# Hybrid layer of stick-breaking attention and gated depthwise convolution with layer norms

A Trainium2 kernel in Tile, and a series of changes to it. Each change is traced through the code, then its result is given.

The kernel handles 2048 tokens in two halves. Each half normalises the tokens into the transposed hi/lo tiles `xh` and `xl`, then `phase_a` walks eight head pairs over ticks (m, j) of 256 queries by 256 keys. At tick i it transposes that tick's scanned weights (`turn`), computes the scores of tick i + 2 (`scores`), fills TensorE with projection, gate and convolution jobs through `Feed`, and accumulates value differences (`weigh`). TensorE keeps code order under `tc.manual_schedule`, while Tile places the other engines' work and its semaphores; tags with one to six slots decide when a tile can be written. `phase_b` normalises the convolution output and applies both gated output projections, and `phase_c` applies the last projection, the residual and the post norm.

## The inputs

The reference program's inputs, by name, type and shape:

~~~text
x: float32 [1, 2048, 1024]
meta_tokens: float32 [16, 1024]
emb_ln_g: float32 [1024]
emb_ln_b: float32 [1024]
w_in: float32 [1, 1024, 9216]
dw_w: float32 [1, 31, 1024]
dw_b: float32 [1, 1024]
conv_ln_g: float32 [1, 1024]
conv_ln_b: float32 [1, 1024]
w_attn_out: float32 [1, 1024, 1024]
w_conv_out: float32 [1, 1024, 1024]
w_out: float32 [1, 1024, 1024]
post_ln_g: float32 [1, 1024]
post_ln_b: float32 [1, 1024]
~~~

## The kernel

This version passes the check below.

~~~python
from contextlib import ExitStack, contextmanager
import numpy as np
import concourse.bacc as bacc
import concourse.bass as bass
import concourse.tile as tile
from concourse import mybir
from concourse._compat import with_exitstack
from concourse.bass_utils import run_bass_kernel_spmd
from concourse.masks import make_identity
F32 = mybir.dt.float32
F32R = mybir.dt.float32r
AF = mybir.ActivationFunctionType
ALU = mybir.AluOpType
PSUM = bass.MemoryType.PSUM
DRAM = bass.MemoryType.DRAM
P = 128
D = 1024
KC = D // P
SEQ = 2048
META = 16
HALF = 1024
HD = 64
NPAIR = 8
TAPS = 31
EPS = 1e-5
ALPHA = 2.0 ** 0.25
HIGH = 4000
LOW = 4000
SCALE = HD ** -0.5
XW = 1056
KM = 32 - META
FW = 1120
@with_exitstack
def tile_stickbreak_hybrid(ctx: ExitStack, tc: tile.TileContext, t, out: bass.AP):
    nc = tc.nc
    const = ctx.enter_context(tc.tile_pool(name="const", bufs=1))
    dram = ctx.enter_context(tc.tile_pool(name="dram", bufs=1, space=DRAM))
    wp = ctx.enter_context(tc.tile_pool(name="wp", bufs=2))
    xp = ctx.enter_context(tc.tile_pool(name="xp", bufs=1))
    sgp = ctx.enter_context(tc.tile_pool(name="sgp", bufs=2))
    psp = ctx.enter_context(tc.tile_pool(name="psp", bufs=2, space=PSUM))
    def bank(tag, bufs):
        return psp.tile([P, 512], F32, tag=tag, bufs=bufs, name="ps_" + tag)
    xn_d = dram.tile([SEQ, D], F32, name="xn_d")
    k_d = dram.tile([NPAIR, 2, P, META + HALF], F32R, name="k_d")
    dv_d = dram.tile([NPAIR, P, D], F32, name="dv_d")
    vm_d = dram.tile([NPAIR, P, 4 * HD], F32, name="vm_d")
    og_d = dram.tile([D, SEQ], F32, name="og_d")
    c_d = dram.tile([D, SEQ], F32, name="c_d")
    zc_d = dram.tile([D, SEQ], F32, name="zc_d")
    ga_d = dram.tile([D, SEQ], F32, name="ga_d")
    gc_d = dram.tile([D, SEQ], F32, name="gc_d")
    h_d = dram.tile([D, SEQ], F32, name="h_d")
    ident = const.tile([P, P], F32, name="ident")
    make_identity(nc, ident)
    ones = const.tile([P, P], F32, name="ones")
    nc.vector.memset(ones, 1.0 / D)
    dww = const.tile([P, KC, 32], F32, name="dww")[:, :, 0:TAPS]
    vec = const.tile([P, 4, KC], F32, name="vec")[:, 0:3, :]
    tail = const.tile([P, KC, 32], F32, name="tail")[:, :, 0:TAPS - 1]
    vlast = const.tile([P, 32], F32, name="vlast")[:, 0:NPAIR]
    @contextmanager
    def background():
        tc.cur_priority += LOW
        yield
        tc.cur_priority -= LOW
    def newton_rstd(pool, n, var, shape, eng=None):
        eng = eng or nc.vector
        ve = pool.tile(shape, F32, tag=n + "_v", name=n + "_v", bufs=1)
        nc.vector.tensor_scalar(ve, var, EPS, None, ALU.add)
        r = pool.tile(shape, F32, tag=n + "_r", name=n + "_r", bufs=1)
        nc.scalar.activation(r, ve, AF.Sqrt)
        nc.vector.reciprocal(r, r)
        q = pool.tile(shape, F32, tag=n + "_q", name=n + "_q", bufs=1)
        eng.tensor_tensor(q, r, r, ALU.mult)
        eng.tensor_tensor(q, q, ve, ALU.mult)
        nc.vector.tensor_scalar(q, q, -0.5, 1.5, ALU.mult, ALU.add)
        eng.tensor_tensor(r, r, q, ALU.mult)
        return r
    def row_stats(pool, xt, n):
        st = pool.tile([P, 2, 6], F32, tag="st", name="st", bufs=2)
        for g in range(2):
            nc.vector.bn_stats(st[0:n, g, :], xt[0:n, g * 512:(g + 1) * 512])
        mv = pool.tile([P, 2], F32, tag="mv", name="mv", bufs=2)
        nc.vector.bn_aggr(mv[0:n], st[0:n])
        ve = pool.tile([P, 1], F32, tag="rs_v", name="rs_v", bufs=2)
        nc.vector.tensor_scalar(ve[0:n], mv[0:n, 1:2], EPS, None, ALU.add)
        r = pool.tile([P, 1], F32, tag="rs_r", name="rs_r", bufs=2)
        nc.scalar.activation(r[0:n], ve[0:n], AF.Sqrt)
        nc.vector.reciprocal(r[0:n], r[0:n])
        q = pool.tile([P, 1], F32, tag="rs_q", name="rs_q", bufs=2)
        nc.vector.scalar_tensor_tensor(q[0:n], r[0:n], r[0:n], ve[0:n], ALU.mult, ALU.mult)
        nc.vector.tensor_scalar(q[0:n], q[0:n], -0.5, 1.5, ALU.mult, ALU.add)
        nc.vector.tensor_tensor(r[0:n], r[0:n], q[0:n], ALU.mult)
        return mv, r
    def norm_apply(dst, src, mv, r, g, b, n=P, cols=slice(0, D)):
        nc.vector.scalar_tensor_tensor(dst[0:n, cols], src[0:n, cols], mv[0:n, 0:1], g[0:n, cols],
                                       ALU.subtract, ALU.mult)
        nc.vector.scalar_tensor_tensor(dst[0:n, cols], dst[0:n, cols], r[0:n], b[0:n, cols],
                                       ALU.mult, ALU.add)
    def bcast(pool, src, name):
        b = pool.tile([P, D], F32, tag=name, name=name, bufs=1)
        nc.sync.dma_start(out=b, in_=src.rearrange("(o d) -> o d", o=1).broadcast_to([P, D]))
        return b
    kept = {}
    def split_w(key, src, shape=(KC, P), pool=None, bufs=2):
        wh = (pool or wp).tile([P, *shape], F32R, tag="wh", name="wh", bufs=bufs)
        wl = (pool or wp).tile([P, *shape], F32R, tag="wl", name="wl", bufs=bufs)
        if key in kept:
            for i, x in enumerate((wh, wl)):
                nc.sync.dma_start(out=x.bitcast(F32), in_=kept[key][i])
            return wh, wl
        raw = wp.tile([P, *shape], F32, tag="raw", name="raw")
        nc.sync.dma_start(out=raw, in_=src)
        nc.scalar.copy(wh, raw)
        nc.vector.tensor_tensor(wl, raw, wh.bitcast(F32), ALU.subtract)
        kept[key] = dram.tile([2, P, *shape], F32, name="kept_" + "_".join(map(str, key)))
        for i, x in enumerate((wh, wl)):
            nc.sync.dma_start(out=kept[key][i], in_=x.bitcast(F32))
        return wh, wl
    w_in = t["w_in"][0].rearrange("(k p) c -> p k c", p=P)
    def w_chunk(seg, i, **kw):
        c = seg * D + i * P
        return split_w(("in", seg, i), w_in[:, :, c:c + P], **kw)
    def mm3_steps(ps, w, xh, xl, c0, n):
        wh, wl = w
        for k in range(KC):
            xhk, xlk = xh[:, k, c0:c0 + n], xl[:, k, c0:c0 + n]
            nc.tensor.matmul(ps, wh[:, k, :], xhk, start=(k == 0), stop=False)
            nc.tensor.matmul(ps, wh[:, k, :], xlk, start=False, stop=False)
            nc.tensor.matmul(ps, wl[:, k, :], xhk, start=False, stop=(k == KC - 1))
            yield 3 * n
    def mm3(*a):
        for _ in mm3_steps(*a):
            pass
    def setup():
        with tc.tile_pool(name="setup", bufs=1) as sp:
            rows = sp.tile([TAPS, D], F32, name="rows")
            nc.sync.dma_start(out=rows, in_=t["dw_w"][0])
            vrow = sp.tile([3 * KC, P], F32, name="vrow")
            for i, n in enumerate(("dw_b", "conv_ln_g", "conv_ln_b")):
                nc.sync.dma_start(out=vrow[i * KC:(i + 1) * KC, :],
                                  in_=t[n].rearrange("o (k p) -> (o k) p", p=P))
            tp = bank("aT", 2)
            for k in range(KC):
                nc.tensor.transpose(tp[:, k * 32:k * 32 + TAPS], rows[:, k * P:(k + 1) * P], ident[0:TAPS, 0:TAPS])
            nc.vector.tensor_copy(dww, tp[:, 0:KC * 32].rearrange("p (k c) -> p k c", c=32)[:, :, 0:TAPS])
            tp = bank("aT", 2)
            nc.tensor.transpose(tp[:, 0:3 * KC], vrow, ident[0:3 * KC, 0:3 * KC])
            nc.vector.tensor_copy(vec, tp[:, 0:3 * KC].rearrange("p (a k) -> p a k", k=KC))
    def alloc_x(width):
        return [xp.tile([P, KC * XW], F32R, tag=n, name=n)[:, 0:KC * width].rearrange("p (k c) -> p k c", c=width)
                for n in ("xh", "xl")]
    def load_gb(g, b):
        for dst, src in ((g, t["emb_ln_g"]), (b, t["emb_ln_b"])):
            nc.sync.dma_start(out=dst, in_=src.rearrange("(o d) -> o d", o=1).broadcast_to([P, D]))
    def build_tile(pool, g, b, xh, xl, src, n, col, dst, xbufs, first=False):
        xt = pool.tile([P, D], F32, tag="bx", name="bx", bufs=xbufs)
        for q in range(2 if first else 1):
            c = slice(q * 512, (q + 1) * 512) if first else slice(0, D)
            nc.sync.dma_start(out=xt[0:n, c], in_=src[:, c])
        if first:
            load_gb(g, b)
        mv, r = row_stats(pool, xt, n)
        xn = xt
        norm_apply(xn, xt, mv, r, g, b, n)
        if dst is not None:
            nc.sync.dma_start(out=dst, in_=xn[0:n])
        for q in range(2):
            tp = bank("aT", 2)
            for k in range(4):
                nc.tensor.transpose(tp[:, k * n:(k + 1) * n],
                                    xn[0:n, (4 * q + k) * P:(4 * q + k + 1) * P], ident[0:n, 0:n])
            tv = tp[:, 0:4 * n].rearrange("p (k c) -> p k c", c=n)
            hi = xh[:, 4 * q:4 * q + 4, col:col + n]
            nc.scalar.copy(hi, tv)
            nc.vector.tensor_tensor(xl[:, 4 * q:4 * q + 4, col:col + n], tv, hi.bitcast(F32), ALU.subtract)
    def build(pool, hf, xh, xl, xbufs=3):
        g, b = (pool.tile([P, D], F32, tag=n, name=n, bufs=1) for n in ("eg", "eb"))
        for i in range(HALF // P):
            r0 = hf * HALF + i * P
            if i == 0 and hf == 1:
                load_gb(g, b)
            build_tile(pool, g, b, xh, xl, t["x"][0, r0:r0 + P, :], P, i * P, xn_d[r0:r0 + P, :], xbufs,
                       hf == 0 and i == 0)
        if hf == 0:
            build_tile(pool, g, b, xh, xl, t["meta_tokens"], META, HALF, None, xbufs)
    def gate_evac(ps, i, c0, n, kind):
        sg = sgp.tile([P, 512], F32, tag="sg", name="sg")
        nc.scalar.activation(sg[:, 0:n], ps, AF.Sigmoid)
        if kind == "zc":
            nc.vector.tensor_tensor(sg[:, 0:n], ps, sg[:, 0:n], ALU.mult)
        dst = {"zc": zc_d, "ga": ga_d, "gc": gc_d}[kind]
        nc.sync.dma_start(out=dst[i * P:(i + 1) * P, c0:c0 + n], in_=sg[:, 0:n])
    SEG = {"zc": 6, "ga": 7, "gc": 8}
    def gates(hf, xh, xl, items, n=512):
        for (kind, i) in items:
            w = w_chunk(SEG[kind], i)
            for c in range(0, HALF, n):
                ps = bank("mm", 2)[:, 0:n]
                mm3(ps, w, xh, xl, c, n)
                gate_evac(ps, i, hf * HALF + c, n, kind)
    def first_gates(pool, xh, xl, items, n=256):
        ws = [w_chunk(SEG[kind], i, pool=pool, bufs=len(items)) for kind, i in items]
        for c in range(0, HALF, n):
            for (kind, i), w in zip(items, ws):
                ps = bank("mm", 2)[:, 0:n]
                mm3(ps, w, xh, xl, c, n)
                gate_evac(ps, i, c, n, kind)
    def phase_a(hf, xh, xl, gate_items):
        off = META if hf == 0 else 0
        if hf == 0:
            kchunks = [(0, 352, [(0, 352, META)]), (352, 352, [(0, 352, META + 352)]),
                       (704, 336, [(0, 320, META + 704), (320, META, 0)])]
        else:
            kchunks = [(c, 512, [(0, 512, c)]) for c in (0, 512)]
        halves = [(c, 512, [(0, 512, c)]) for c in (0, 512)]
        ticks = [(m, j) for m in range(4 * hf, 4 * hf + 4) for j in range(m, -1, -1)]
        T = len(ticks)
        last0 = max(i for i, (m, j) in enumerate(ticks) if m < 4 * hf + 2)
        lasthi = max(i for i, (m, j) in enumerate(ticks) if j >= 4 * hf)
        VO = 32
        with tc.tile_pool(name=f"pa{hf}", bufs=1) as pa, tc.manual_schedule(engines={mybir.EngineType.PE}):
            d1 = pa.tile([P, FW], F32, name="d1")
            nc.gpsimd.memset(d1, 0.0)
            if hf == 0:
                vms = [pa.tile([P, 4, HD], F32, name=f"vm{i}") for i in range(2)]
                for x in vms:
                    nc.gpsimd.memset(x, 0.0)
            own = [slice(h * HD, (h + 1) * HD) for h in range(2)]
            oth = own[::-1]
            pairs = [{} for _ in range(NPAIR)]
            class Job:
                def __init__(self, seg, i, chunks, begin, evac, first=0):
                    self.seg, self.i, self.chunks, self.begin, self.evac, self.first = seg, i, chunks, begin, evac, first
                    self.cost = 3 * KC * sum(n for _, n, _ in chunks)
                    self.w = None
                def load(self):
                    if self.w is None:
                        self.w = w_chunk(self.seg, self.i)
                def steps(self):
                    st = self.begin() if self.begin else None
                    for (c, n, parts) in self.chunks:
                        ps = bank("mm", 2)[:, 0:n]
                        for cost in mm3_steps(ps, self.w, xh, xl, c, n):
                            yield cost
                        self.evac(st, ps, c, n, parts)
            def turn_v(p):
                dT = pairs[p]["dT"]
                dv = pa.tile([P, 8, P], F32, tag="dv1", name="dv1", bufs=2 - hf)
                for e in range(2):
                    tp = bank("aT", 2)
                    for b in range(4):
                        c = VO + (4 * e + b) * P
                        nc.tensor.transpose(tp[:, b * P:(b + 1) * P], dT[:, c:c + P], ident)
                    nc.scalar.copy(dv[:, 4 * e:4 * e + 4, :], tp.rearrange("p (b c) -> p b c", c=P))
                pairs[p]["dv"] = [dv]
                if hf == 0:
                    nc.sync.dma_start(out=dv_d[p], in_=dv)
            def turn_vm(p):
                tp = bank("aT", 2)
                nc.tensor.transpose(tp[0:META, 0:P], pairs[p]["dT"][:, VO - META:VO], ident)
                vm = vms[p % 2]
                for s in range(4):
                    nc.scalar.copy(vm[32 * s:32 * s + META, s, :], tp[0:META, own[s // 2]])
                pairs[p]["vm"] = vm
                nc.sync.dma_start(out=vm_d[p], in_=vm)
            def job_v(p):
                def begin():
                    vT = pa.tile([P, VO + HALF], F32, tag="vT", name="vT", bufs=1)
                    if hf == 0:
                        nc.gpsimd.memset(vT[:, VO - META - 1:VO - META], 0.0)
                    else:
                        nc.gpsimd.tensor_copy(vT[:, VO - 1:VO], vlast[:, p:p + 1])
                    return vT
                def evac(vT, ps, c, n, parts):
                    for (p0, l, d0) in parts:
                        d0 += VO - off
                        nc.scalar.copy(vT[:, d0:d0 + l], ps[:, p0:p0 + l])
                    if c + n < HALF:
                        return
                    if hf == 0:
                        nc.gpsimd.tensor_copy(vlast[:, p:p + 1], vT[:, VO + HALF - 1:VO + HALF])
                    vL = pa.tile([P, 32], F32, tag="vL", name="vL", bufs=2)[:, 0:8]
                    nc.scalar.copy(vL, vT[:, VO + P - 1:VO + HALF:P])
                    dT = pa.tile([P, VO + HALF], F32, tag="dT", name="dT", bufs=1)
                    a = VO - off
                    nc.vector.tensor_tensor(dT[:, a:], vT[:, a - 1:VO + HALF - 1], vT[:, a:], ALU.subtract)
                    pairs[p]["dT"], pairs[p]["vL"] = dT, vL
                return Job(2, p, kchunks, begin, evac)
            def job_k(p):
                def begin():
                    ka = [pa.tile([P, 32 + HALF], F32R, tag=f"ka{h}", name=f"ka{h}", bufs=2)[:, KM:] for h in range(2)]
                    ks = ka
                    if hf == 1:
                        for h in range(2):
                            nc.gpsimd.dma_start(out=ka[h], in_=k_d[p, h])
                        ks = [pa.tile([P, HALF], F32R, tag=f"kb{h}", name=f"kb{h}", bufs=2) for h in range(2)]
                    pairs[p]["k"] = (ka, ks)
                    return ks
                def evac(ks, ps, c, n, parts):
                    for (p0, l, d0) in parts:
                        for h in range(2):
                            nc.scalar.copy(ks[h][own[h], d0:d0 + l], ps[own[h], p0:p0 + l])
                        for h in range(2):
                            nc.vector.tensor_tensor(ks[h][oth[h], d0:d0 + l], ps[own[h], p0:p0 + l],
                                                    ks[h][own[h], d0:d0 + l].bitcast(F32), ALU.subtract)
                    if hf == 0 and c + n >= HALF:
                        for h in range(2):
                            nc.sync.dma_start(out=k_d[p, h].bitcast(F32), in_=ks[h].bitcast(F32))
                return Job(1, p, kchunks, begin, evac)
            def job_q(p, ci, first=0):
                def begin():
                    qs = [[pa.tile([P, 512], F32R, tag=f"q{h}{s}{ci}", name=f"q{h}{s}{ci}") for s in range(2)]
                          for h in range(2)]
                    pairs[p][f"q{ci}"] = qs
                    return qs
                def evac(qs, ps, c, n, parts):
                    for h in range(2):
                        for d in (own[h], oth[h]):
                            nc.scalar.copy(qs[h][0][d], ps[own[h]])
                    for h in range(2):
                        nc.vector.tensor_tensor(qs[h][1][own[h]], ps[own[h]], qs[h][0][own[h]].bitcast(F32),
                                                ALU.subtract)
                        nc.gpsimd.tensor_copy(qs[h][1][oth[h]], qs[h][1][own[h]].bitcast(F32))
                return Job(0, p, halves[ci:ci + 1], begin, evac, first)
            def job_z(p):
                def evac(st, ps, c, n, parts):
                    sg = sgp.tile([P, 512], F32, tag="sg", name="sg")
                    nc.scalar.activation(sg, ps, AF.Sigmoid)
                    z = pa.tile([P, 512], F32, tag="za", name="za", bufs=4)
                    nc.vector.tensor_tensor(z, ps, sg, ALU.mult)
                    pairs[p].setdefault("z", []).append(z)
                return Job(3, p, halves, None, evac)
            def job_g(kind, i):
                def evac(st, ps, c, n, parts):
                    gate_evac(ps, i, hf * HALF + c, n, kind)
                return Job(SEG[kind], i, halves, None, evac)
            def jobs_conv(i):
                pad = TAPS - 1 - off
                us = []
                def begin():
                    u = pa.tile([P, 32 + HALF], F32, tag="u", name="u", bufs=2 - hf)[:, 0:TAPS - 1 + HALF]
                    if hf == 0:
                        nc.gpsimd.memset(u[:, 0:pad], 0.0)
                    else:
                        nc.gpsimd.tensor_copy(u[:, 0:pad], tail[:, i, :])
                    us.append(u)
                def evac_g(st, ps, c, n, parts):
                    for (p0, l, d0) in parts:
                        nc.scalar.activation(us[0][:, pad + d0:pad + d0 + l], ps[:, p0:p0 + l], AF.Sigmoid)
                def evac_u(st, ps, c, n, parts):
                    u = us[0]
                    for (p0, l, d0) in parts:
                        d = u[:, pad + d0:pad + d0 + l]
                        nc.vector.tensor_tensor(d, ps[:, p0:p0 + l], d, ALU.mult)
                    if c + n < HALF:
                        return
                    if hf == 0:
                        nc.gpsimd.tensor_copy(tail[:, i, :], u[:, HALF:HALF + TAPS - 1])
                    acc = pa.tile([P, HALF], F32, tag="acc", name="acc", bufs=2 - hf)
                    with background():
                        w = HALF // 2
                        for e in range(2):
                            x = e * w
                            a = acc[:, x:x + w]
                            nc.vector.tensor_scalar(a, u[:, x:x + w], dww[:, i, 0:1], vec[:, 0, i:i + 1],
                                                    ALU.mult, ALU.add)
                            for k in range(1, TAPS):
                                nc.vector.scalar_tensor_tensor(a, u[:, x + k:x + k + w], dww[:, i, k:k + 1], a,
                                                               ALU.mult, ALU.add)
                        nc.sync.dma_start(out=c_d[i * P:(i + 1) * P, hf * HALF:(hf + 1) * HALF], in_=acc)
                return [Job(5, i, kchunks, begin, evac_g), Job(4, i, kchunks, None, evac_u)]
            live = {}
            def scores(p, i):
                m, j = ticks[i]
                diag, low = j == m, j == 0
                m0 = META if low else 0
                nk = 256 + m0
                ka, kb = pairs[p]["k"]
                kp = kb if j // 4 == hf else ka
                qs = pairs[p][f"q{(m - 4 * hf) // 2}"]
                ks0 = META + 256 * j - m0 if j < 4 else 256 * (j - 4)
                f = pa.tile([P, FW], F32, tag="f", name="f", bufs=3)
                f = f[:, 0:4 * (nk + 1)].rearrange("p (s c) -> p s c", s=4)
                live[p, i] = f
                for h in range(2):
                    z = None
                    for q in range(2):
                        if low and h + q == 2:
                            yield
                        if low or q == 0:
                            z = bank("z", 3)
                        z0 = 0 if low else q * 256
                        tq = (2 * m + q) % 4
                        tk = slice(tq * P, (tq + 1) * P)
                        for s in range(2):
                            nc.tensor.matmul(z[:, z0:z0 + nk], qs[h][s][:, tk], kp[h][:, ks0:ks0 + nk],
                                             start=(s == 0), stop=(s == 1))
                        if low:
                            nc.scalar.activation(f[:, 2 * h + q, 0:nk], z[:, 0:nk], AF.Sigmoid, scale=-SCALE)
                    if not low:
                        zv = z.rearrange("p (q c) -> p q c", q=2)
                        nc.scalar.activation(f[:, 2 * h:2 * h + 2, 0:nk], zv, AF.Sigmoid, scale=-SCALE)
                nc.gpsimd.memset(f[:, :, nk:nk + 1], 0.0)
                if diag:
                    xv = f[:, :, m0:m0 + 256].rearrange("p (h q) c -> p h q c", h=2)
                    nc.gpsimd.affine_select(out=xv, in_=xv, pattern=[[0, 2], [P, 2], [-1, 256]],
                                            compare_op=ALU.is_gt, fill=1.0, base=0,
                                            channel_multiplier=1)
                dn = d1[:, 0:4 * (nk + 1)].rearrange("p (s c) -> p s c", s=4)
                if diag:
                    nc.vector.memset(dn[:, :, nk:nk + 1], 1.0)
                else:
                    if low:
                        nc.vector.memset(d1[:, 0:4 * 257].rearrange("p (s c) -> p s c", s=4)[:, :, 256:257], 0.0)
                    nc.vector.tensor_copy(dn[:, :, nk:nk + 1], live[p, i - 1][:, :, 0:1])
                ff = f.rearrange("p s c -> p (s c)")[:, ::-1]
                dd = d1[:, 0:4 * (nk + 1)][:, ::-1]
                nc.vector.tensor_tensor_scan(ff, ff, dd, 0.0, ALU.mult, ALU.add)
                if low:
                    fm = pa.tile([P, P], F32, tag="fm", name="fm", bufs=2)
                    nc.vector.tensor_copy(fm.rearrange("p (s c) -> p s c", s=4), f[:, :, 0:32])
                    live["fm", p, i] = fm
                    nc.vector.memset(dn[:, :, nk:nk + 1], 0.0)
                yield
            def turn(p, i):
                m, j = ticks[i]
                m0 = META if j == 0 else 0
                f = live[p, i]
                aT = []
                for h in range(2):
                    tp = bank("aT", 2)
                    for blk in range(2):
                        for q in range(2):
                            if j == m and blk > q:
                                continue
                            c = m0 + blk * P
                            nc.tensor.transpose(tp[:, (2 * blk + q) * P:(2 * blk + q + 1) * P],
                                                f[:, 2 * h + q, c:c + P], ident)
                    a = pa.tile([P, 512], F32, tag="at", name="at", bufs=3)
                    if j == m:
                        nc.scalar.copy(a[:, 0:256], tp[:, 0:256])
                        nc.scalar.copy(a[:, 384:512], tp[:, 384:512])
                    else:
                        nc.scalar.copy(a, tp)
                    aT.append(a)
                return aT
            def turn_meta(fm):
                tp = bank("aT", 2)
                nc.tensor.transpose(tp[:, 0:P], fm, ident)
                a = pa.tile([P, P], F32, tag="am", name="am", bufs=2)
                nc.scalar.copy(a, tp[:, 0:P])
                return a
            def weigh(p, i, aT, am):
                m, j = ticks[i]
                if j == m:
                    live["o"] = bank("o", 1)[:, 0:256]
                o_ps = live["o"]
                dv = pairs[p]["dv"][0] if j // 4 == hf else pairs[p]["dv0"]
                for blk in range(2):
                    b8 = 2 * (j % 4) + blk
                    c = blk * P if j == m else 0
                    for h in range(2):
                        nc.tensor.matmul(o_ps[own[h], c:256], dv[:, b8, own[h]],
                                         aT[h][:, blk * 256 + c:blk * 256 + 256],
                                         start=(j == m and blk == 0), stop=False)
                if j > 0:
                    return
                vm = pairs[p]["vm"]
                for q in range(2):
                    for h in range(2):
                        nc.tensor.matmul(o_ps[own[h], q * P:(q + 1) * P], vm[:, 2 * h + q, :], am,
                                         start=False, stop=(q == 1))
                z = pairs[p]["z"][(m - 4 * hf) // 2]
                og = pa.tile([P, 256], F32, tag="og", name="og", bufs=2)
                for q in range(2):
                    b = 2 * (m % 4) + q
                    g0 = (b % 4) * P
                    qs = slice(q * P, (q + 1) * P)
                    nc.vector.scalar_tensor_tensor(og[:, qs], o_ps[:, qs], pairs[p]["vL"][:, b:b + 1], z[:, g0:g0 + P],
                                                   ALU.add, ALU.mult)
                nc.sync.dma_start(out=og_d[p * P:(p + 1) * P, m * 256:(m + 1) * 256], in_=og)
            gq = list(gate_items)
            def take(n):
                r = [job_g(*g) for g in gq[:n]]
                del gq[:n]
                return r
            prep = [job_k(0), job_q(0, 0), job_v(0), job_z(0), job_q(0, 1)] + jobs_conv(0)
            body, rest = [], []
            for p in range(NPAIR):
                a, b, n = [], [], p + 1
                if hf == 1 and p > 0:
                    a.append(job_q(p, 1))
                if n < NPAIR:
                    cv = jobs_conv(n)
                    if hf == 0:
                        a += [job_k(n), job_v(n), job_q(n, 0, last0 - 1), cv[0], cv[1], job_z(n)]
                        b += [job_q(n, 1, T - 2)] + take(1)
                    else:
                        a += [job_v(n), job_k(n)] + cv + [job_q(n, 0, last0 - 1), job_z(n)]
                        b += take(1)
                else:
                    a += take(7 if hf == 0 else 6)
                    b += take(1 if hf == 0 else 2)
                body.append(a)
                rest.append(b)
            flat = prep + [x for ab in zip(body, rest) for l in ab for x in l]
            pos = {id(x): i for i, x in enumerate(flat)}
            def run(job):
                job.load()
                nxt = flat[pos[id(job)] + 1:][:1]
                for x in nxt:
                    x.load()
                yield from job.steps()
            class Feed:
                def __init__(self, jobs):
                    self.jobs, self.left, self.cur = list(jobs), sum(x.cost for x in jobs), None
                def fill(self, cols, step=10 ** 6):
                    while cols > 0:
                        if self.cur is None:
                            if not self.jobs or self.jobs[0].first > step:
                                return
                            self.cur = run(self.jobs.pop(0))
                        n = next(self.cur, None)
                        if n is None:
                            self.cur = None
                        else:
                            cols -= n
                            self.left -= n
                def finish(self, step):
                    self.fill(10 ** 9, step)
                    assert not self.jobs and self.cur is None
            def score_all(p, i):
                with tc.high_priority(HIGH):
                    for _ in scores(p, i):
                        pass
            feed = Feed(prep[:3])
            feed.finish(0)
            score_all(0, 0)
            feed = Feed(prep[3:4])
            feed.finish(0)
            score_all(0, 1)
            feed = Feed(prep[4:])
            feed.fill(3 * KC * 300)
            turn_v(0)
            feed.fill(3 * KC * 300)
            if hf == 0:
                turn_vm(0)
            feed.finish(0)
            for p in range(NPAIR):
                if hf == 1:
                    pairs[p]["dv0"] = pa.tile([P, 8, P], F32, tag="dv0", name="dv0", bufs=1)
                    nc.sync.dma_start(out=pairs[p]["dv0"], in_=dv_d[p])
                    pairs[p]["vm"] = pa.tile([P, 4, HD], F32, tag="vmt", name="vmt", bufs=1)
                    nc.sync.dma_start(out=pairs[p]["vm"], in_=vm_d[p])
                fa, fb = Feed(body[p]), Feed(rest[p])
                for i in range(T):
                    fd, n = (fa, T - 2 - i) if i < T - 2 else (fb, T - i)
                    quota = fd.left // n
                    before = fd.left
                    with tc.high_priority(HIGH):
                        aT, am = turn(p, i), None
                    p2, i2 = (p, i + 2) if i + 2 < T else (p + 1, i + 2 - T)
                    if p2 < NPAIR:
                        with tc.high_priority(HIGH):
                            sc = scores(p2, i2)
                            next(sc)
                        if ticks[i2][1] == 0:
                            fd.fill(1536, i)
                            with tc.high_priority(HIGH):
                                next(sc)
                    if ticks[i][1] == 0:
                        with tc.high_priority(HIGH):
                            am = turn_meta(live.pop(("fm", p, i)))
                    fd.fill(3000, i)
                    with tc.high_priority(HIGH):
                        weigh(p, i, aT, am)
                    live.pop((p, i - 1), None)
                    if p + 1 < NPAIR:
                        if i == (4 if hf == 0 else lasthi + 1):
                            assert "dT" in pairs[p + 1]
                            turn_v(p + 1)
                        elif i == 5 and hf == 0:
                            turn_vm(p + 1)
                    fd.fill(quota - (before - fd.left), i)
                    if n == 1:
                        fd.finish(i)
            return gq
    def phase_b(hf, nxt, between):
        with tc.tile_pool(name=f"pb{hf}", bufs=1) as pb:
            def small(tag, bufs=2):
                return pb.tile([P, 512], F32, tag=tag, name=tag, bufs=bufs)
            def cols(s):
                return slice(hf * HALF + s * 512, hf * HALF + (s + 1) * 512)
            def conv_norm(s):
                cs = cols(s)
                d = [small(f"d{i}", 1) for i in range(KC)]
                for i in range(KC):
                    nc.sync.dma_start(out=d[i], in_=c_d[i * P:(i + 1) * P, cs])
                acc = small("cs", 1)
                nc.vector.tensor_tensor(acc, d[0], d[1], ALU.add)
                for i in range(2, KC):
                    nc.vector.tensor_tensor(acc, acc, d[i], ALU.add)
                mu = bank("z", 3)
                nc.tensor.matmul(mu, ones, acc, start=True, stop=True)
                acc = small("cs", 1)
                for i in range(KC):
                    nc.vector.tensor_tensor(d[i], d[i], mu, ALU.subtract)
                    if i == 0:
                        nc.scalar.activation(acc, d[i], AF.Square)
                    else:
                        sq = small("sq")
                        nc.scalar.activation(sq, d[i], AF.Square)
                        nc.gpsimd.tensor_tensor(acc, acc, sq, ALU.add)
                var = bank("z", 3)
                nc.tensor.matmul(var, ones, acc, start=True, stop=True)
                ve = small("sq")
                nc.vector.tensor_scalar(ve, var, EPS, None, ALU.add)
                r = small("r", 1)
                nc.scalar.activation(r, ve, AF.Sqrt)
                nc.vector.reciprocal(r, r)
                q = small("sq")
                nc.vector.tensor_tensor(q, r, r, ALU.mult)
                nc.vector.tensor_tensor(q, q, ve, ALU.mult)
                nc.vector.tensor_scalar(q, q, -0.5, 1.5, ALU.mult, ALU.add)
                nc.vector.tensor_tensor(r, r, q, ALU.mult)
                for i in range(KC):
                    zc = small("zc")
                    nc.sync.dma_start(out=zc, in_=zc_d[i * P:(i + 1) * P, cs])
                    nc.vector.tensor_tensor(d[i], d[i], r, ALU.mult)
                    nc.vector.tensor_scalar(d[i], d[i], vec[:, 1, i:i + 1], vec[:, 2, i:i + 1], ALU.mult, ALU.add)
                    nc.gpsimd.tensor_tensor(zc, zc, d[i], ALU.mult)
                    sg = small("sq")
                    nc.scalar.activation(sg, d[i], AF.Sigmoid)
                    nc.vector.tensor_tensor(d[i], zc, sg, ALU.mult)
                return d
            def split_act(srcs=None, s=0):
                hi = [pb.tile([P, 512], F32R, tag=f"ah{k}", name=f"ah{k}") for k in range(KC)]
                lo = [pb.tile([P, 512], F32R, tag=f"al{k}", name=f"al{k}") for k in range(KC)]
                for k in range(KC):
                    if srcs is None:
                        src = small("or", 4 - hf)
                        nc.sync.dma_start(out=src, in_=og_d[k * P:(k + 1) * P, cols(s)])
                    else:
                        src = srcs[k]
                    nc.scalar.copy(hi[k], src)
                    nc.vector.tensor_tensor(lo[k], src, hi[k].bitcast(F32), ALU.subtract)
                return hi, lo
            def branch(s, wname, gate_d, hi, lo, h, first):
                cs = cols(s)
                wv = t[wname][0].rearrange("(k p) c -> p k c", p=P)
                for j in range(KC):
                    wh, wl = split_w((wname, j), wv[:, :, j * P:(j + 1) * P])
                    gt = small("gt")
                    nc.sync.dma_start(out=gt, in_=gate_d[j * P:(j + 1) * P, cs])
                    ps = bank("mm", 2)
                    for k in range(KC):
                        nc.tensor.matmul(ps, wh[:, k, :], hi[k], start=(k == 0), stop=False)
                        nc.tensor.matmul(ps, wh[:, k, :], lo[k], start=False, stop=False)
                        nc.tensor.matmul(ps, wl[:, k, :], hi[k], start=False, stop=(k == KC - 1))
                    if first:
                        nc.vector.tensor_tensor(h[j], ps, gt, ALU.mult)
                    else:
                        nc.vector.tensor_tensor(gt, ps, gt, ALU.mult)
                        nc.gpsimd.tensor_tensor(h[j], h[j], gt, ALU.add)
                        nc.sync.dma_start(out=h_d[j * P:(j + 1) * P, cs], in_=h[j])
            between()
            d = conv_norm(0)
            for s in range(2):
                h = [small(f"h{j}", 1) for j in range(KC)]
                with tc.high_priority(HIGH):
                    hi, lo = split_act(None, s)
                branch(s, "w_attn_out", ga_d, hi, lo, h, True)
                with tc.high_priority(HIGH):
                    hi, lo = split_act(d)
                if s == 0:
                    d = conv_norm(1)
                branch(s, "w_conv_out", gc_d, hi, lo, h, False)
                if s == 0 and nxt is not None:
                    build(pb, hf + 1, *nxt())
    def load_wout():
        wh, wl = alloc_x(D)
        wo = t["w_out"][0]
        for k in range(KC):
            hi, lo = wh[:, k, 0:D], wl[:, k, 0:D]
            raw = wp.tile([P, D], F32, tag="raw", name="raw")
            nc.sync.dma_start(out=raw, in_=wo[k * P:(k + 1) * P, :])
            nc.scalar.copy(hi, raw)
            nc.vector.tensor_tensor(lo, raw, hi.bitcast(F32), ALU.subtract)
        return wh, wl
    def phase_c(hp, wh, wl):
        hv = h_d.rearrange("(k p) c -> p k c", p=P)
        banks = [("z", 3), ("aT", 2), ("z", 3), ("aT", 2), ("z", 3), ("o", 1), ("mm", 2), ("mm", 2)]
        with tc.tile_pool(name="pc", bufs=2) as pc:
            pg = bcast(pc, t["post_ln_g"][0], "pg")
            pbias = bcast(pc, t["post_ln_b"][0], "pbias")
            for g in range(SEQ // P):
                r0 = g * P
                raw = hp.tile([P, KC, P], F32, tag="hr", name="hr")
                nc.sync.dma_start(out=raw, in_=hv[:, :, r0:r0 + P])
                hi = hp.tile([P, KC, P], F32R, tag="hh", name="hh")
                nc.scalar.copy(hi, raw)
                lo = hp.tile([P, KC, P], F32R, tag="hl", name="hl")
                nc.vector.tensor_tensor(lo, raw, hi.bitcast(F32), ALU.subtract)
                xn = pc.tile([P, D], F32, tag="xn", name="xn", bufs=3)
                nc.sync.dma_start(out=xn, in_=xn_d[r0:r0 + P, :])
                y = pc.tile([P, D], F32, tag="y", name="y")
                for e in range(2):
                    ps = bank(*banks[(2 * g + e) % 8])
                    es = slice(e * 512, (e + 1) * 512)
                    for k in range(KC):
                        a, b = hi[:, k, :], lo[:, k, :]
                        nc.tensor.matmul(ps, a, wh[:, k, es], start=(k == 0), stop=False)
                        nc.tensor.matmul(ps, b, wh[:, k, es], start=False, stop=False)
                        nc.tensor.matmul(ps, a, wl[:, k, es], start=False, stop=(k == KC - 1))
                    nc.vector.scalar_tensor_tensor(y[:, es], xn[:, es], ALPHA, ps, ALU.mult, ALU.add)
                mv, r = row_stats(pc, y, P)
                o = pc.tile([P, D], F32, tag="ot", name="ot")
                for e in range(2):
                    cs = slice(e * 512, (e + 1) * 512)
                    norm_apply(o, y, mv, r, pg, pbias, P, cs)
                    nc.sync.dma_start(out=out[0, r0:r0 + P, cs], in_=o[:, cs])
    nxt_x = []
    def alloc_x_next():
        nxt_x.append(alloc_x(HALF))
        return nxt_x[0]
    allg = [(k, i) for k in ("zc", "ga", "gc") for i in range(KC)]
    x0 = alloc_x(XW)
    order0 = allg[8:14] + allg[0:8] + allg[14:]
    NF = 6
    with tc.tile_pool(name="bld", bufs=1) as bp:
        build(bp, 0, *x0, xbufs=2)
        first_gates(bp, *x0, order0[:NF])
        setup()
    r0 = phase_a(0, *x0, order0[NF:])
    assert all(g[0] != "zc" for g in r0)
    phase_b(0, alloc_x_next, lambda: gates(0, *x0, r0))
    x1 = nxt_x[0]
    n1 = 2
    gates(1, *x1, allg[:n1])
    r1 = phase_a(1, *x1, allg[n1:])
    assert all(g[0] != "zc" for g in r1)
    hp = ctx.enter_context(tc.tile_pool(name="hp", bufs=2))
    wo = []
    def before_b1():
        gates(1, *x1, r1)
        wo.append(load_wout())
    phase_b(1, None, before_b1)
    phase_c(hp, *wo[0])
def kernel(**inputs):
    names = ["x", "meta_tokens", "emb_ln_g", "emb_ln_b", "w_in", "dw_w", "dw_b", "conv_ln_g", "conv_ln_b",
             "w_attn_out", "w_conv_out", "w_out", "post_ln_g", "post_ln_b"]
    arrays = [np.ascontiguousarray(np.asarray(inputs[n])) for n in names]
    nc = bacc.Bacc("TRN2", target_bir_lowering=False, num_devices=1)
    aps = {n: nc.dram_tensor(n, a.shape, mybir.dt.from_np(a.dtype), kind="ExternalInput").ap()
           for n, a in zip(names, arrays)}
    out = nc.dram_tensor("out", (1, SEQ, D), F32, kind="ExternalOutput").ap()
    with tile.TileContext(nc, schedule_with_timeline_sim=True) as tc:
        tile_stickbreak_hybrid(tc, aps, out)
    res = run_bass_kernel_spmd(nc, [dict(zip(names, arrays))], core_ids=[0])
    return res.results[0]["out"]
~~~

## The check

Each version is built for the chip and then run in the instruction-level simulator with its race detector on. The run must end, and the outputs must be finite and agree with the reference within bounds. A version can fail by a data race (a PSUM bank conflict among them), a semaphore race, a deadlock, NaN or inf, wrong values, a read of memory that it has not written, or a refusal by the build. The simulator fills memory that was never written with NaN and refuses most reads of bytes that still belong to an earlier tile. Tile gives a tile its slot at its first write; tiles of one tag take their slots in the order in which the code first writes them, while other ready work may be reordered; a deadlock over slots is found when the kernel is built.

## Change 1, to the kernel above

~~~diff
--- before.py
+++ after.py
@@ -217,6 +217,14 @@
         halves = [(c, 512, [(0, 512, c)]) for c in (0, 512)]
         ticks = [(m, j) for m in range(4 * hf, 4 * hf + 4) for j in range(m, -1, -1)]
         T = len(ticks)
+        due = [0] * T
+        for m in range(4 * hf, 4 * hf + 4):
+            i, n = ticks.index((m, m)), m + 1
+            parts = -(-n // 3)
+            for g in range(parts):
+                size = n // parts + (g < n % parts)
+                i += size
+                due[i - 1] = size
         last0 = max(i for i, (m, j) in enumerate(ticks) if m < 4 * hf + 2)
         lasthi = max(i for i, (m, j) in enumerate(ticks) if j >= 4 * hf)
         VO = 32
@@ -283,10 +291,10 @@
                         nc.gpsimd.tensor_copy(vlast[:, p:p + 1], vT[:, VO + HALF - 1:VO + HALF])
                     vL = pa.tile([P, 32], F32, tag="vL", name="vL", bufs=2)[:, 0:8]
                     nc.scalar.copy(vL, vT[:, VO + P - 1:VO + HALF:P])
-                    dT = pa.tile([P, VO + HALF], F32, tag="dT", name="dT", bufs=1)
                     a = VO - off
-                    nc.vector.tensor_tensor(dT[:, a:], vT[:, a - 1:VO + HALF - 1], vT[:, a:], ALU.subtract)
-                    pairs[p]["dT"], pairs[p]["vL"] = dT, vL
+                    nc.vector.tensor_tensor(vT[:, a:][:, ::-1], vT[:, a - 1:VO + HALF - 1][:, ::-1], vT[:, a:][:, ::-1],
+                                            ALU.subtract)
+                    pairs[p]["dT"], pairs[p]["vL"] = vT, vL
                 return Job(2, p, kchunks, begin, evac)
             def job_k(p):
                 def begin():
@@ -419,7 +427,7 @@
                 dd = d1[:, 0:4 * (nk + 1)][:, ::-1]
                 nc.vector.tensor_tensor_scan(ff, ff, dd, 0.0, ALU.mult, ALU.add)
                 if low:
-                    fm = pa.tile([P, P], F32, tag="fm", name="fm", bufs=2)
+                    fm = pa.tile([P, P], F32, tag="fm", name="fm", bufs=1)
                     nc.vector.tensor_copy(fm.rearrange("p (s c) -> p s c", s=4), f[:, :, 0:32])
                     live["fm", p, i] = fm
                     nc.vector.memset(dn[:, :, nk:nk + 1], 0.0)
@@ -438,7 +446,7 @@
                             c = m0 + blk * P
                             nc.tensor.transpose(tp[:, (2 * blk + q) * P:(2 * blk + q + 1) * P],
                                                 f[:, 2 * h + q, c:c + P], ident)
-                    a = pa.tile([P, 512], F32, tag="at", name="at", bufs=3)
+                    a = pa.tile([P, 512], F32, tag="at", name="at", bufs=6)
                     if j == m:
                         nc.scalar.copy(a[:, 0:256], tp[:, 0:256])
                         nc.scalar.copy(a[:, 384:512], tp[:, 384:512])
@@ -449,7 +457,7 @@
             def turn_meta(fm):
                 tp = bank("aT", 2)
                 nc.tensor.transpose(tp[:, 0:P], fm, ident)
-                a = pa.tile([P, P], F32, tag="am", name="am", bufs=2)
+                a = pa.tile([P, P], F32, tag="am", name="am", bufs=1)
                 nc.scalar.copy(a, tp[:, 0:P])
                 return a
             def weigh(p, i, aT, am):
@@ -473,7 +481,7 @@
                         nc.tensor.matmul(o_ps[own[h], q * P:(q + 1) * P], vm[:, 2 * h + q, :], am,
                                          start=False, stop=(q == 1))
                 z = pairs[p]["z"][(m - 4 * hf) // 2]
-                og = pa.tile([P, 256], F32, tag="og", name="og", bufs=2)
+                og = pa.tile([P, 256], F32, tag="og", name="og", bufs=2 - hf)
                 for q in range(2):
                     b = 2 * (m % 4) + q
                     g0 = (b % 4) * P
@@ -554,7 +562,7 @@
                     nc.sync.dma_start(out=pairs[p]["dv0"], in_=dv_d[p])
                     pairs[p]["vm"] = pa.tile([P, 4, HD], F32, tag="vmt", name="vmt", bufs=1)
                     nc.sync.dma_start(out=pairs[p]["vm"], in_=vm_d[p])
-                fa, fb = Feed(body[p]), Feed(rest[p])
+                fa, fb, pend = Feed(body[p]), Feed(rest[p]), []
                 for i in range(T):
                     fd, n = (fa, T - 2 - i) if i < T - 2 else (fb, T - i)
                     quota = fd.left // n
@@ -573,12 +581,17 @@
                     if ticks[i][1] == 0:
                         with tc.high_priority(HIGH):
                             am = turn_meta(live.pop(("fm", p, i)))
-                    fd.fill(3000, i)
-                    with tc.high_priority(HIGH):
-                        weigh(p, i, aT, am)
+                    pend.append((i, aT, am))
+                    if due[i]:
+                        fd.fill(3000, i)
+                        assert len(pend) == due[i]
+                        with tc.high_priority(HIGH):
+                            for a in pend:
+                                weigh(p, *a)
+                        pend.clear()
                     live.pop((p, i - 1), None)
                     if p + 1 < NPAIR:
-                        if i == (4 if hf == 0 else lasthi + 1):
+                        if i == (4 if hf == 0 else next(x for x in range(lasthi, T) if due[x])):
                             assert "dT" in pairs[p + 1]
                             turn_v(p + 1)
                         elif i == 5 and hf == 0:
~~~

The change queues `weigh` calls in `pend` and runs them in groups set by `due`, computes the value differences in place in `vT` with reversed views, and resizes `fm`, `at`, `am` and `og`. Two things are to be checked: whether every single-slot `fm` tile can be freed by its `turn_meta` without blocking the PE order, and whether the reversed subtraction reads each `vT` element before overwriting it.

Iteration `i` runs `scores` for tick `i + 2`, then `turn_meta` for tick `i`. First-half low ticks are 0, 2, 5 and 9 of 10. The tightest case is the next pair's tick 0, scored in iteration 8, before iteration 9 reads tick 9's `fm`. The Vector copy into the new `fm` waits, holding one of three `f` slots; tick 9 and the next pair's tick 1 use the others. No PE instruction ahead of `turn_meta` needs the waiting tile, so the transpose runs and the slot frees. Second-half low ticks lie at least five apart.

The reversed views go from high columns to low. Column c receives column c-1 minus c, and no later element reads c. The Trainium skill (VectorE: DVE Perf Modes) gives fp32 `tensor_tensor` only the one-element mode, so the view's order holds. The single `vT` slot now stays taken until `turn_v` and `turn_vm` have read it; the next `job_v` comes in the next pair's feed, after both.

Groups in `due` hold at most three ticks, so six `at` tiles, and close at each low tick. In the second half `turn_v(p + 1)` follows tick 23's flush, which includes `lasthi`, 21.

Verdict: it passes the check.

Result: the version passed the check.

## Change 2, on top of change 1

~~~diff
--- before.py
+++ after.py
@@ -427,7 +427,7 @@
                 dd = d1[:, 0:4 * (nk + 1)][:, ::-1]
                 nc.vector.tensor_tensor_scan(ff, ff, dd, 0.0, ALU.mult, ALU.add)
                 if low:
-                    fm = pa.tile([P, P], F32, tag="fm", name="fm", bufs=1)
+                    fm = pa.tile([P, P], F32, tag="fm", name="fm", bufs=2)
                     nc.vector.tensor_copy(fm.rearrange("p (s c) -> p s c", s=4), f[:, :, 0:32])
                     live["fm", p, i] = fm
                     nc.vector.memset(dn[:, :, nk:nk + 1], 0.0)
@@ -591,7 +591,7 @@
                         pend.clear()
                     live.pop((p, i - 1), None)
                     if p + 1 < NPAIR:
-                        if i == (4 if hf == 0 else next(x for x in range(lasthi, T) if due[x])):
+                        if i == (4 if hf == 0 else lasthi + 1):
                             assert "dT" in pairs[p + 1]
                             turn_v(p + 1)
                         elif i == 5 and hf == 0:
~~~

The change gives `fm` two slots and, in the second half, calls `turn_v(p + 1)` at tick `lasthi + 1` rather than at the first tick from `lasthi` on with a nonzero `due`. Two things are to be checked: whether every `weigh` that reads pair `p`'s single `dv1` tile precedes `turn_v(p + 1)` in PE order, and whether the `pa` pool fits in SBUF with the second `fm` slot.

In the second half m = 7 occupies ticks 18 to 25, and `due` flushes them at 20, 23 and 25. `lasthi` is 21, the tick (7, 4), whose `weigh` reads `pairs[p]["dv"][0]` because 4 // 4 equals `hf`. That call stays in `pend` until tick 23, while `turn_v(p + 1)` now stands at tick 22.

The `dv1` tag has `2 - hf` = 1 slot, held by pair 0's tile. The two transposed halves of `turn_v(1)` fill both `aT` banks, and each `nc.scalar.copy` into the new `dv1` tile waits for that slot. After the fill that ends iteration 22, PE's fixed order comes to `turn(0, 23)`, whose first transpose needs an `aT` bank. Tick 21's `weigh`, which must read the old `dv1` before it is released, stands behind that transpose.

The second `fm` slot makes this `pa` pool 110 KiB. The Trainium skill (SBUF — State Buffer) gives about 208 KiB usable, and the other pools take 97.25, so memory fits. The circle `dv1`, `aT`, PE order, `weigh` never opens.

Verdict: it deadlocks.

Result: the version deadlocked.

~~~text
DeadlockException: Deadlock detected!
Tile xh_25663 (needed by I-25667, InstTensorCopy from kernel.py::702) is waiting for a slot of tag 'xh' (without tag= or offset=, a tile's tag is its name) of pool 'xp' (bufs=1); all of that tag's slots are held by xh_11721.
Tile raw_25673 (needed by I-25674, InstDMACopy from kernel.py::701) is waiting for a slot of tag 'raw' (without tag= or offset=, a tile's tag is its name) of pool 'wp' (bufs=2); all of that tag's slots are held by raw_25665, raw_25669.
Tile dv0_14711 (needed by I-14712, InstDMACopy from kernel.py::562) is waiting for a slot of tag 'dv0' (without tag= or offset=, a tile's tag is its name) of pool 'pa1' (bufs=1); all of that tag's slots are held by dv0_13242.
[cut]
~~~

## Change 3, on top of change 1

~~~diff
--- before.py
+++ after.py
@@ -427,7 +427,7 @@
                 dd = d1[:, 0:4 * (nk + 1)][:, ::-1]
                 nc.vector.tensor_tensor_scan(ff, ff, dd, 0.0, ALU.mult, ALU.add)
                 if low:
-                    fm = pa.tile([P, P], F32, tag="fm", name="fm", bufs=1)
+                    fm = pa.tile([P, P], F32, tag="fm", name="fm", bufs=2)
                     nc.vector.tensor_copy(fm.rearrange("p (s c) -> p s c", s=4), f[:, :, 0:32])
                     live["fm", p, i] = fm
                     nc.vector.memset(dn[:, :, nk:nk + 1], 0.0)
@@ -446,7 +446,7 @@
                             c = m0 + blk * P
                             nc.tensor.transpose(tp[:, (2 * blk + q) * P:(2 * blk + q + 1) * P],
                                                 f[:, 2 * h + q, c:c + P], ident)
-                    a = pa.tile([P, 512], F32, tag="at", name="at", bufs=6)
+                    a = pa.tile([P, 512], F32, tag="at", name="at", bufs=3)
                     if j == m:
                         nc.scalar.copy(a[:, 0:256], tp[:, 0:256])
                         nc.scalar.copy(a[:, 384:512], tp[:, 384:512])
~~~

The change gives the `fm` tag two slots and lowers the `at` tag from six slots to three, leaving the grouped `weigh` calls as they are. Two things are to be checked: whether the `at` slots cover all the tiles that `pend` holds before a flush, and whether two `fm` slots cover the low ticks that `scores` writes ahead of `turn_meta`.

Each `turn` writes two `at` tiles, and their readers, the `weigh` matmuls, wait in `pend` until a tick with nonzero `due`. In the first half ticks 3, 4 and 5 form one group with `due[5]` = 3, so six tiles must be held in three slots.

Tick 3 takes two slots and tick 4's head 0 the third. Tick 4's head 1 copy waits, holding one of the two `aT` banks; `turn_v(p + 1)` at tick 4 passes through the other. At tick 5 `turn` fills that other bank for head 0, whose copy also waits for `at`, and head 1's transposes find no bank. PE keeps code order, so `weigh` for tick 3, which would free `at`, is stuck behind them. Ticks 1 and 2 get through, because after tick 2's `turn` only `turn_meta` needs a bank and one is free.

Tick 2's `fm` is written in iteration 0 beside tick 0's unread one, and two slots cover that. The circle `at`, `aT`, PE order, `weigh` closes in pair 0.

Verdict: it deadlocks.

Result: the version deadlocked.

~~~text
DeadlockException: Deadlock detected!
Tile vT_3149 (needed by I-3150, InstMemset from kernel.py::280) is waiting for a slot of tag 'vT' (without tag= or offset=, a tile's tag is its name) of pool 'pa0' (bufs=1); all of that tag's slots are held by vT_2031.
Tile at_2299 (needed by I-2300, InstTensorCopy from kernel.py::454) is waiting for a slot of tag 'at' (without tag= or offset=, a tile's tag is its name) of pool 'pa0' (bufs=3); all of that tag's slots are held by at_2191, at_2198, at_2292.
Tile wh_2633 (needed by I-2635, InstDMACopy from kernel.py::111) is waiting for a slot of tag 'wh' (without tag= or offset=, a tile's tag is its name) of pool 'wp' (bufs=2); all of that tag's slots are held by wh_2251, wh_2422.
[cut]
~~~

## Change 4, on top of change 1

~~~diff
--- before.py
+++ after.py
@@ -427,7 +427,7 @@
                 dd = d1[:, 0:4 * (nk + 1)][:, ::-1]
                 nc.vector.tensor_tensor_scan(ff, ff, dd, 0.0, ALU.mult, ALU.add)
                 if low:
-                    fm = pa.tile([P, P], F32, tag="fm", name="fm", bufs=1)
+                    fm = pa.tile([P, P], F32, tag="fm", name="fm", bufs=2)
                     nc.vector.tensor_copy(fm.rearrange("p (s c) -> p s c", s=4), f[:, :, 0:32])
                     live["fm", p, i] = fm
                     nc.vector.memset(dn[:, :, nk:nk + 1], 0.0)
~~~

The change raises the `fm` tag in `scores` from one slot to two and alters nothing else. Two things are to be checked: whether the `pa` pool of each half still fits in SBUF beside the other open pools, and whether each `fm` tile keeps its slot until its `turn_meta` transpose has read it, including where `scores` runs ahead into the next pair.

Outside the `pa` pool, `const` takes 3.25 KiB per partition, `wp` 24, `xp` 66 and `sgp` 4, which is 97.25 of 208 usable and leaves 110.75. In the second half `ka` takes 16.5, `kb` 16, the `q` tags 16, `f` 13.125, `at` 12, `za` 8, `fm` now 1, and the remaining tags 27.375. That is 110 KiB, which fits. The first half has no `kb` or `dv0` and comes to 104.125 KiB.

An `fm` tile is written in iteration i - 2, or before the loop for pair 0's tick 0, and read by the transpose in `turn_meta` in iteration i. In the first half, iteration 0 writes tick 2's tile while tick 0's is unread. Iteration 8 writes the next pair's tick 0 while tick 9's is unread until iteration 9, and the next pair's tick 2 comes only after that read. Two tiles are therefore the most that coexist. The key `("fm", p, i)` names pair and tick, so each `live.pop` hands over its own tile, and Tile releases a slot only after its accessors.

Verdict: it passes the check.

Result: the version passed the check.

## Change 5, on top of change 4

~~~diff
--- before.py
+++ after.py
@@ -481,7 +481,7 @@
                         nc.tensor.matmul(o_ps[own[h], q * P:(q + 1) * P], vm[:, 2 * h + q, :], am,
                                          start=False, stop=(q == 1))
                 z = pairs[p]["z"][(m - 4 * hf) // 2]
-                og = pa.tile([P, 256], F32, tag="og", name="og", bufs=2 - hf)
+                og = pa.tile([P, 256], F32, tag="og", name="og", bufs=2)
                 for q in range(2):
                     b = 2 * (m % 4) + q
                     g0 = (b % 4) * P
~~~

The change gives the `og` tag in `weigh` two slots in both halves, where the second half had one. Two things are to be checked: whether the `pa` pool of the second half fits in SBUF with the added `og` slot beside the other open pools, and whether each `og` slot is rewritten only after its DMA into `og_d` has read it.

In the version it starts from, the second half's `pa` pool holds, in KiB per partition, `ka` 16.5, `kb` 16, the `q` tags 16, `f` 13.125, `at` 12, `za` 8, `fm` 1, `og` 1 and 26.375 for the other tags, 110 in all. An `og` tile is `[P, 256]` of F32, 1,024 bytes, so its second slot makes 111 KiB, or 113,664 bytes. The open pools outside it are `const` 3.25, `wp` 24, `xp` 66 and `sgp` 4, which is 97.25 of 208 usable. That leaves no more than 110.75 KiB, or 113,408 bytes. The pool is at least 256 bytes too large.

Each `og` tile is written by two `nc.vector.scalar_tensor_tensor` calls and read by one `nc.sync.dma_start` into `og_d`. Tile makes the next writer of a slot wait for that DMA, with one slot or two, so reuse is in order.

Capacity decides: the second half's `pa` pool cannot be placed, and the kernel is not built.

Verdict: the build refuses it.

Result: the version was refused by the build.

~~~text
ValueError: Not enough space for pool "pa1" with 111 kb per partition, max_allocated=0 in MemoryType.SB. There was 110.59375 kb per partition left
  Pool allocated at kernel.py:231
  line 773, in kernel: tile_stickbreak_hybrid(tc, aps, out)
~~~

## Change 6, on top of change 4

~~~diff
--- before.py
+++ after.py
@@ -457,7 +457,7 @@
             def turn_meta(fm):
                 tp = bank("aT", 2)
                 nc.tensor.transpose(tp[:, 0:P], fm, ident)
-                a = pa.tile([P, P], F32, tag="am", name="am", bufs=1)
+                a = pa.tile([P, P], F32, tag="am", name="am", bufs=2)
                 nc.scalar.copy(a, tp[:, 0:P])
                 return a
             def weigh(p, i, aT, am):
~~~

The change raises the `am` tag in `turn_meta` from one slot to two and alters nothing else. Two things are to be checked: whether the `pa` pool of each half fits in SBUF with the added `am` slot, and whether each `am` tile keeps its slot until the `weigh` queued with it in `pend` has issued its meta matmuls.

An `am` tile is `[P, P]` of F32, 512 bytes. In the version it starts from, the second half's `pa` pool takes 112,640 bytes per partition, of which `ka` and `kb` are 33,280, the `q` tags 16,384, `f` 13,440 and `at` 12,288. The second `am` slot makes 113,152 bytes, 110.5 KiB. `const`, `wp`, `xp` and `sgp` take 97.25 of 208 KiB usable and leave 110.75, so it fits. The first half reaches 104.625 KiB and fits too.

`turn_meta` runs only where `ticks[i][1] == 0`. For each m the groups in `due` sum to `m + 1` ticks, so the last one ends exactly at (m, 0) and `due[i]` is nonzero there. The tile is appended to `pend` and, in that same iteration, `weigh` issues the four matmuls that read `am`. Entries with j above 0 carry None and return earlier. At most one `am` is thus unread at a time, and Tile frees its slot only after those matmuls, so two slots hold.

Verdict: it passes the check.

Result: the version passed the check.
